# A change to a kernel

A Trainium2 kernel in Tile for eight cores. Each change is traced through the code before it is run; then its result is given, and at the end why.

## The reference

~~~python
import math
import jax, jax.numpy as jnp
from jax import lax
import numpy as np
D_MODEL = 2048
BATCH = 1
SEQ = 256
DEPTH = 1
D_PLE = 256
D_MIX = D_MODEL
POOL_WIDTH = D_MIX // 2
POOL_GROUPS = 4
POOL_GC = POOL_WIDTH // POOL_GROUPS
POOL_WINDOWS = (2, 4, 8, 16)
ATTN_HEADS = 8
HEAD_DIM = 128
ATTN_WIDTH = ATTN_HEADS * HEAD_DIM
IDX_HEADS = 16
IDX_DIM = 64
TOPK_MAX = 256
N_BUCKETS = 32
MAX_DISTANCE = 128
D_FF = 5632
CONV_WIDTH = 3
Q_BLOCK = 128
EPS = 1e-6
IN_SIZES = (POOL_WIDTH, ATTN_WIDTH, ATTN_WIDTH, ATTN_WIDTH,
            IDX_HEADS * IDX_DIM, IDX_DIM, IDX_HEADS)
D_IN = sum(IN_SIZES)
kernel_name = "hymba_pool_dsa_convffn_ple"
def rmsnorm(x, g):
    xf = x.astype(jnp.float32)
    y = xf * lax.rsqrt(jnp.mean(xf * xf, axis=-1, keepdims=True) + EPS)
    return (y * g.astype(jnp.float32)).astype(x.dtype)
def t5_bucket(dist):
    n = jnp.maximum(dist, 0)
    max_exact = N_BUCKETS // 2
    nf = jnp.maximum(n, 1).astype(jnp.float32)
    large = max_exact + (jnp.log(nf / max_exact) / math.log(MAX_DISTANCE / max_exact)
                         * (N_BUCKETS - max_exact)).astype(jnp.int32)
    large = jnp.minimum(large, N_BUCKETS - 1)
    return jnp.where(n < max_exact, n, large)
def pool_mixer(u, w_pool, pool_scale):
    B, S, _ = u.shape
    uf = u.astype(jnp.float32).reshape(B, S, POOL_GROUPS, POOL_GC)
    cs0 = jnp.concatenate([jnp.zeros((B, 1, POOL_GROUPS, POOL_GC), jnp.float32),
                           jnp.cumsum(uf, axis=1)], axis=1)
    t = jnp.arange(S)
    means = []
    for g, w in enumerate(POOL_WINDOWS):
        lo = jnp.maximum(t + 1 - w, 0)
        wsum = cs0[:, t + 1, g] - cs0[:, lo, g]
        count = (t + 1 - lo).astype(jnp.float32)
        means.append(wsum / count[None, :, None])
    pooled = (jnp.stack(means, axis=2) - uf).astype(u.dtype)
    y = jnp.einsum('bsgc,gcd->bsgd', pooled, w_pool).reshape(B, S, POOL_WIDTH)
    return y * pool_scale
def dsa_attention(q, k, v, q_idx, k_idx, w_idx, rel_bias):
    B, S = q.shape[0], q.shape[1]
    topk = min(TOPK_MAX, S // 4)
    nb = S // Q_BLOCK
    s_pos = jnp.arange(S)
    idx_scale = (IDX_HEADS ** -0.5) * (IDX_DIM ** -0.5)
    k_idx_f = k_idx.astype(jnp.float32)
    def to_blocks(a):
        return a.reshape(B, nb, Q_BLOCK, *a.shape[2:]).swapaxes(0, 1)
    gather = jax.vmap(lambda kb, ib: kb[ib])
    def one_block(args):
        blk, qb, qib, wb = args
        t_pos = blk * Q_BLOCK + jnp.arange(Q_BLOCK)
        dots = jnp.einsum('bqhd,bsd->bhqs', qib.astype(jnp.float32), k_idx_f)
        score = jnp.einsum('bqh,bhqs->bqs', wb.astype(jnp.float32) * idx_scale,
                           jax.nn.relu(dots))
        causal = s_pos[None, :] <= t_pos[:, None]
        score = jnp.where(causal[None], score, -jnp.inf)
        _, sel = lax.top_k(score, topk)
        k_sel = gather(k, sel)
        v_sel = gather(v, sel)
        dist = t_pos[None, :, None] - sel
        valid = dist >= 0
        bias = rel_bias[t5_bucket(dist)].astype(jnp.float32)
        logits = (jnp.einsum('bqhd,bqkhd->bhqk', qb.astype(jnp.float32),
                             k_sel.astype(jnp.float32)) * (HEAD_DIM ** -0.5)
                  + bias.transpose(0, 3, 1, 2))
        logits = jnp.where(valid[:, None], logits, -jnp.inf)
        probs = jax.nn.softmax(logits, axis=-1)
        out = jnp.einsum('bhqk,bqkhd->bqhd', probs, v_sel.astype(jnp.float32))
        return out.astype(q.dtype)
    outs = lax.map(one_block, (jnp.arange(nb), to_blocks(q), to_blocks(q_idx), to_blocks(w_idx)))
    return outs.swapaxes(0, 1).reshape(B, S, ATTN_HEADS * HEAD_DIM)
def conv_ffn(h, w_up, conv_w, conv_b, w_down):
    S = h.shape[1]
    u = h @ w_up
    upad = jnp.pad(u, ((0, 0), (CONV_WIDTH - 1, 0), (0, 0)))
    uc = sum(upad[:, j:j + S] * conv_w[j] for j in range(CONV_WIDTH)) + conv_b
    gate, val = jnp.split(uc, 2, axis=-1)
    return (jax.nn.silu(gate) * val) @ w_down
def setup_float32(seed: int = 0) -> dict:
    key = jax.random.key(0)
    ks = jax.random.split(key, 20)
    f32 = jnp.float32
    nrm = lambda k, shape, scale: jax.random.normal(k, shape, f32) * scale
    return {
        "x": nrm(ks[0], (BATCH, SEQ, D_MODEL), 1.0),
        "p": nrm(ks[1], (DEPTH, BATCH, SEQ, D_PLE), 1.0),
        "g_mix": 1.0 + nrm(ks[2], (DEPTH, D_MODEL), 0.02),
        "w_in": nrm(ks[3], (DEPTH, D_MODEL, D_IN), D_MODEL ** -0.5),
        "w_pool": nrm(ks[4], (DEPTH, POOL_GROUPS, POOL_GC, POOL_GC), POOL_GC ** -0.5),
        "pool_scale": 1.0 + nrm(ks[5], (DEPTH, POOL_WIDTH), 0.02),
        "rel_bias": nrm(ks[6], (N_BUCKETS, ATTN_HEADS), 0.5),
        "w_out": nrm(ks[7], (DEPTH, D_MIX, D_MODEL), D_MIX ** -0.5),
        "g_ffn": 1.0 + nrm(ks[8], (DEPTH, D_MODEL), 0.02),
        "w_up": nrm(ks[9], (DEPTH, D_MODEL, 2 * D_FF), D_MODEL ** -0.5),
        "conv_w": 1.0 / CONV_WIDTH + nrm(ks[10], (DEPTH, CONV_WIDTH, 2 * D_FF), 0.2),
        "conv_b": nrm(ks[11], (DEPTH, 2 * D_FF), 0.01),
        "w_down": nrm(ks[12], (DEPTH, D_FF, D_MODEL), D_FF ** -0.5),
        "g_ple": 1.0 + nrm(ks[13], (DEPTH, D_MODEL), 0.02),
        "w_ple_gate": nrm(ks[14], (DEPTH, D_MODEL, D_MODEL), D_MODEL ** -0.5),
        "w_ple_proj": nrm(ks[15], (DEPTH, D_PLE, D_MODEL), D_PLE ** -0.5),
        "g_final": 1.0 + nrm(ks[16], (D_MODEL,), 0.02),
    }
def reference_float32(x, p, g_mix, w_in, w_pool, pool_scale, rel_bias, w_out, g_ffn, w_up,
              conv_w, conv_b, w_down, g_ple, w_ple_gate, w_ple_proj, g_final):
    B, S, _ = x.shape
    offs = np.cumsum((0,) + IN_SIZES).tolist()
    for i in range(DEPTH):
        h = rmsnorm(x, g_mix[i])
        proj = h @ w_in[i]
        u_pool, q, k, v, q_idx, k_idx, w_idx = [proj[..., offs[j]:offs[j + 1]]
                                                 for j in range(len(IN_SIZES))]
        pool_out = pool_mixer(u_pool, w_pool[i], pool_scale[i])
        attn_out = dsa_attention(q.reshape(B, S, ATTN_HEADS, HEAD_DIM),
                                 k.reshape(B, S, ATTN_HEADS, HEAD_DIM),
                                 v.reshape(B, S, ATTN_HEADS, HEAD_DIM),
                                 q_idx.reshape(B, S, IDX_HEADS, IDX_DIM),
                                 k_idx, w_idx, rel_bias)
        x = x + jnp.concatenate([pool_out, attn_out], axis=-1) @ w_out[i]
        x = x + conv_ffn(rmsnorm(x, g_ffn[i]), w_up[i], conv_w[i], conv_b[i], w_down[i])
        gate = jax.nn.sigmoid(rmsnorm(x, g_ple[i]) @ w_ple_gate[i])
        x = x + (p[i] @ w_ple_proj[i]) * gate
    return rmsnorm(x, g_final)
_drawn_inputs = setup_float32
def setup_float32(seed=0):
    import zlib
    import numpy as np
    out = dict(_drawn_inputs(seed))
    spreads = {}
    factors = {'g_mix': 2.865,
     'pool_scale': 5.534,
     'g_ffn': 8.0,
     'conv_b': 22.703,
     'g_ple': 64.0,
     'g_final': 8.433}
    for name, (base, spread) in spreads.items():
        noise = np.random.default_rng([zlib.crc32(name.encode()), seed]).standard_normal(out[name].shape)
        drawn = base * np.exp(spread * noise) if base else spread * noise
        out[name] = __import__('jax').numpy.asarray(drawn.astype(out[name].dtype))
    for name, factor in factors.items():
        out[name] = (out[name] * factor).astype(out[name].dtype)
    return out
def setup_inputs():
    return {k: jnp.asarray(v).astype(jnp.bfloat16) for k, v in setup_float32(0).items()}
def reference(**inputs):
    out = reference_float32(**{k: v.astype(jnp.float32) for k, v in inputs.items()})
    return jax.tree.map(lambda v: v.astype(jnp.bfloat16), out)
~~~

## The kernel

This version passes the check below. Parts that the changes do not touch are left out, as marked.

~~~python
import math
import numpy as np
import concourse.bass as bass
from concourse import mybir
from concourse.replica_groups import get_cc_xor_peer_info
BF = mybir.dt.bfloat16
FH = mybir.dt.float16
F32 = mybir.dt.float32
AF = mybir.ActivationFunctionType
ALU = mybir.AluOpType
AX = mybir.AxisListType
C = ("core_a", "core_b", "hbm")
G = [list(range(8))]
NEG = -1e30
SENT = -3e38
EPS = 1e-6
def input_shard_spec():
    return {
        "w_pool": (None, ("core_a", "core_b"), None, None),
        "pool_scale": (None, C),
        "rel_bias": (None, C),
        "w_out": (None, None, C),
        "g_ffn": (None, C),
        "w_down": (None, None, C),
        "g_ple": (None, C),
        "w_ple_gate": (None, None, C),
        "w_ple_proj": (None, None, C),
        "g_final": (C,),
    }
def _t5_bucket(n):
    n = np.maximum(n, 0)
    nf = np.maximum(n, 1).astype(np.float32)
    large = 16 + (np.log(nf / np.float32(16)) / np.float32(math.log(8.0)) * np.float32(16)).astype(np.int32)
    large = np.minimum(large, 31)
    return np.where(n < 16, n, large)
def _bf(a):
    import ml_dtypes
    return np.ascontiguousarray(a.astype(np.float32).astype(ml_dtypes.bfloat16))
def _consts():
    ident = np.eye(128)
    m = np.arange(128)
    e = (m[:, None] % 32 == np.arange(32)[None, :]).astype(np.float32)
# ... lines 43 to 65 left out
def kernel(tc, ins, outs):
    nc = tc.nc
    import contextlib
    with contextlib.ExitStack() as st:
        sb = st.enter_context(tc.sbuf_pool(name="sb", bufs=1))
        psA = st.enter_context(tc.psum_pool(name="psA", bufs=4))
        psB = st.enter_context(tc.psum_pool(name="psB", bufs=1))
        E = mybir.EngineType
        with tc.manual_schedule(engines={E.PE, E.Activation, E.DVE, E.SP}):
            _body(tc, nc, ins, outs, sb, psA, psB)
def _body(tc, nc, ins, outs, sb, psA, psB):
# ... lines 77 to 80 left out
    def T(shape, dt, name, tag=None):
        return sb.tile(shape, dt, name=name, tag=tag or name)
    def mm(out, lhsT, rhs, start, stop):
        return nc.tensor.matmul(out, lhsT=lhsT, rhs=rhs, start=start, stop=stop)
    class Block:
        def __init__(self, stream, outs):
            self.ctx = tc.collective(replica_groups=G, shared_outs=outs, sems=len(outs), stream=stream)
            self.cc = self.ctx.__enter__()
            self.left = list(self.cc.sems)
        def __call__(self, dst, src, pat, kind="repeat", **sizes):
            r = self.left.pop(0)
            n = self.cc.remote_dma_broadcast_einops(dst, src, remote_sem=r, sizes=sizes or None, **{kind: pat})
            self.cc.wait_inc(r, n, acquire=[dst])
            if not self.left:
                self.ctx.__exit__(None, None, None)
            return self.cc.last_trigger
    def to_peer(blk, dst, src):
        r = blk.left.pop(0)
        n = set()
        for arm in tc.SwitchCoreId((mybir.EngineType.Pool,), n=128):
            peer = get_cc_xor_peer_info(arm.logical, 1, node_id_4=arm.node_id_4)
            blk.cc.remote_dma(dst, src, remote_sem=r, pid=peer.peer_pid, routing_id=peer.peer_routing_id,
                              dma_engine_mask=peer.peer_dma_mask)
            n.add(bin(peer.peer_dma_mask).count("1"))
        (n,) = n
        blk.cc.wait_inc(r, n, acquire=[dst])
    chain = []
    def bulk(out, in_, depth=4, after=None):
        i = nc.sync.dma_start(out=out, in_=in_)
        deps = [chain[-depth]] if len(chain) >= depth else []
        for d in deps + ([after] if after is not None else []):
            tc.add_manual_dep(i.ins, d.ins.name, mybir.DependencyInfo(
                mybir.DependencyClass.Sync, mybir.DependencyReason.DATA), reason="pace")
        chain.append(i)
        return i
    def parts(t, src, n=2, after=None):
        s = 16 // n
        for i in range(n):
            bulk(t[:, s * i:s * i + s], src[:, s * i:s * i + s], after=after if i == 0 else None)
    xtok = T([128, 2, 2048], BF, "xtok", "big0")
    x2d = ins["x"][0].rearrange("(a p) c -> p a c", p=128)
    rows = T([16, 128], BF, "rows")
    rows2 = T([16, 128], BF, "rows2")
    csh = T([128, 548], BF, "csh")
    rel1 = T([32, 1], BF, "rel1")
    nc.scalar.dma_start(out=csh[:, 0:160], in_=d_sh[:, 0:160])
    nc.scalar.dma_start(out=rows[0:16], in_=ins["g_mix"][0].rearrange("(k p) -> k p", p=128))
    for j in range(4):
        nc.sync.dma_start(out=xtok[:, :, 512 * j:512 * j + 512], in_=x2d[:, :, 512 * j:512 * j + 512])
    pid = nc.sync.partition_id()
    mhalf = T([128, 2], F32, "mhalf")
    nc.vector.memset(mhalf[:], -0.5)
    junk = T([128, 2], F32, "junk")
    nc.scalar.copy(junk[:], mhalf[:])
    win = ins["w_in"][0].rearrange("(k p) c -> p k c", p=128)
    wqi = T([128, 8, 256], BF, "wqi", "h0")
    src = win[:, bass.ds((pid % 2) * 8, 8), bass.ds((pid // 2) * 256 + 4096, 256)]
    for i in range(2):
        nc.sync.dma_start(out=wqi[:, 4 * i:4 * i + 4], in_=src[:, 4 * i:4 * i + 4])
    ident = csh[:, 0:128]
    esel = csh[:, 128:160]
    onehot = csh[0:32, 160:416]
    blk = csh[64:80, 416:544].rearrange("h (j n) -> h j n", j=4)
    hsel = csh[0:16, 544:548]
    wki = T([128, 16, 80], BF, "wki", "wki")
    for i in range(2):
        bulk(wki[:, 8 * i:8 * i + 8], win[:, 8 * i:8 * i + 8, 5120:5200])
    nc.sync.dma_start(out=csh[0:80, 160:548], in_=d_sh[0:80, 160:548])
    nc.sync.dma_start(out=rel1[:], in_=ins["rel_bias"][:, :])
    cm = T([32, 256], BF, "cm")
    nc.sync.dma_start(out=cm[:], in_=d_cm[bass.ds(pid, 1)].rearrange("r p s -> (r p) s"))
    wrm = T([128, 256], BF, "wrm", "frow")
    nc.vector.memset(wrm[:], 1.0)
    nc.gpsimd.memset(rows2[:], 0.0)
    ones_f = T([128, 128], F32, "ones_f")
    nc.vector.memset(ones_f[:], 1.0)
    ones_b = T([128, 1], BF, "ones_b")
    nc.vector.memset(ones_b[:], 1.0 / 2048)
    relf = T([32, 128], BF, "relf")
    uts = [T([128, 258], F32, f"u{i}") for i in range(4)]
    for i in range(4):
        nc.gpsimd.memset(uts[i][:, 0:2], 0.0)
    swap = T([64, 64], F32, "swap")
    for h in range(2):
        nc.gpsimd.tensor_copy(swap[:, 32 * h:32 * h + 32], ident[0:64, 32 - 32 * h:64 - 32 * h])
    pid_g = nc.gpsimd.partition_id()
    nc.gpsimd.dma_start(out=rows2[0:2], in_=ins["g_ffn"][0].rearrange("(k p) -> k p", p=128))
    nc.gpsimd.dma_start(out=rows2[2:4], in_=ins["g_ple"][0].rearrange("(k p) -> k p", p=128))
    nc.gpsimd.dma_start(out=rows2[4:5], in_=ins["pool_scale"][:, :])
    crow = T([4, 2, 704], BF, "crow")
    for gv in range(2):
        nc.gpsimd.dma_start(out=crow[0:3, gv], in_=ins["conv_w"][0][:, bass.ds(pid_g * 704 + gv * 5632, 704)])
        nc.gpsimd.dma_start(out=crow[3:4, gv], in_=ins["conv_b"][:, bass.ds(pid_g * 704 + gv * 5632, 704)])
    ps_wrm = psB.tile([128, 256], F32, name="ps_wrm", tag="small")
    def warm(n):
        for _ in range(n):
            mm(ps_wrm[:], wrm[:, 0:128], wrm[:], True, True)
    pid_t = nc.tensor.partition_id()
    warm(6)
    wrm2 = T([128, 1], F32, "wrm2")
    gps = psB.tile([128, 16], BF, name="gps", tag="lg")
    gcol = T([128, 16], F32, "gcol")
    gcol2 = T([128, 16], F32, "gcol2")
# ... lines 184 to 186 left out
    def in_order(i, prev):
        tc.add_manual_dep(i.ins, prev.ins.name, mybir.DependencyInfo(
            mybir.DependencyClass.NoSync, mybir.DependencyReason.SCHED_ONLY), reason="order")
        return i
    def rstd_from(ms, name, after=None):
        r = T([128, ms.shape[-1]], F32, name)
        i = nc.gpsimd.tensor_tensor(out=r[:], in0=ms, in1=mhalf[:, 0:ms.shape[-1]], op=ALU.pow)
        if after is not None:
            in_order(i, after)
        return r
    def eps_slot(shape, name, eps=EPS):
        t = T(shape, F32, name)
        nc.gpsimd.memset(t[:, 8] if len(shape) == 3 and shape[1] == 9 else t[:, :, 4], eps)
        return t
    def diag(r, name, act=False):
        dg = T([128, 2, 128], F32, name + "_dg")
        for a in range(2):
            if act:
                nc.scalar.activation(dg[:, a], ident, AF.Copy, scale=r[:, a:a + 1])
            else:
                nc.vector.tensor_scalar(out=dg[:, a], in0=ident, scalar1=r[:, a:a + 1], scalar2=None, op0=ALU.mult)
        return dg
    def bcast_row(dg, name):
        ps = psB.tile([128, 256], F32, name=name + "_ps", tag="small")
        mm(ps[:], ones_f[:], dg[:].rearrange("p a t -> p (a t)"), True, True)
        o = T([128, 256], F32, name)
        nc.vector.tensor_copy(o[:], ps[:])
        return o
    U0 = (0, 128, 320, 448, 576)
    hT = T([128, 16, 256], FH, "hT", "big1")
    sqj = T([128, 8, 512], BF, "sqj", "big2")
    ss4 = eps_slot([128, 2, 5], "ss4")
    for j in range(4):
        ps_t4 = psA.tile([128, 4, 256], BF, name="ps_t4", tag="mm")
        for i in range(4):
            for a in range(2):
                k = 4 * j + i
                nc.tensor.transpose(ps_t4[:, i, 128 * a:128 * a + 128], xtok[:, a, 128 * k:128 * k + 128], ident)
        if j == 1:
            pid_v = nc.vector.partition_id()
        if j == 0:
            nc.tensor.transpose(gps[:], rows[0:16], ident[0:16, 0:16])
            nc.vector.tensor_copy(gcol[:], gps[:])
        def ev_dve(k, n):
            nc.vector.tensor_tensor(out=hT[:, k:k + n], in0=ps_t4[:, k % 4:k % 4 + n],
                                    in1=gcol[:, k:k + n].unsqueeze(2).to_broadcast([128, n, 256]), op=ALU.mult)
        if j % 2 == 0:
            ev_dve(4 * j, 2)
            ev_dve(4 * j + 2, 2)
        else:
            for k in range(4 * j, 4 * j + 4):
                nc.scalar.activation(hT[:, k], ps_t4[:, k % 4], AF.Copy, scale=gcol[:, k:k + 1])
    def square(a, hh, eng):
        xs = xtok[:, a, 512 * hh:512 * hh + 512]
        if eng == "act":
            nc.scalar.activation(sqj[:, 4 * a + hh], xs, AF.Square, scale=2048.0 ** -0.5, accum_out=ss4[:, a, hh:hh + 1])
        else:
            nc.vector.scalar_tensor_tensor(out=sqj[:, 4 * a + hh], in0=xs, scalar=1.0 / 2048, in1=xs, op0=ALU.mult, op1=ALU.mult,
                                           accum_out=ss4[:, a, hh:hh + 1])
    ps_qi = [psB.tile([128, 256], F32, name=f"ps_qi{cb}", tag=f"acc{cb}") for cb in range(2)]
    g2ps = psB.tile([128, 16], BF, name="g2ps", tag="lg")
    nc.tensor.transpose(g2ps[:], rows2[:], ident[0:16, 0:16])
    warm(2)
    nc.scalar.copy(wrm2[:], ps_wrm[:, 0:1])
    pid_a = nc.scalar.partition_id()
    square(0, 0, "act")
    for hh in range(3):
        square(1, hh, "dve")
        if hh == 0:
            nc.vector.tensor_copy(gcol2[:], g2ps[:])
    hown = hT[:, bass.ds((pid_t % 2) * 8, 8), :]
    for k in range(8):
        for cb in range(2):
            t_qi = mm(ps_qi[cb][:], wqi[:, k, 128 * cb:128 * cb + 128], hown[:, k], k == 0, k == 7)
    qiS = T([128, 8, 2, 2, 16], FH, "qiS")
    nc.vector.tensor_copy(qiS[:, :, 0].rearrange("f s a p -> f a s p"), ps_qi[0][:].rearrange("f (a s p) -> f a s p", a=2, s=8))
    nc.scalar.copy(qiS[:, :, 1].rearrange("f s a p -> f a s p"), ps_qi[1][:].rearrange("f (a s p) -> f a s p", a=2, s=8))
    square(0, 1, "act")
    square(0, 2, "act")
    square(1, 3, "dve")
    square(0, 3, "dve")
    ss1 = T([128, 2], F32, "ss1")
    nc.vector.reduce_sum(ss1[:], ss4[:], axis=AX.X)
    r1 = rstd_from(ss1[:], "r1")
    qi2 = T([128, 8, 2, 32], FH, "qi2")
    msk = T([128, 2, 256], BF, "msk")
    poolT = T([128, 8, 256], BF, "poolT", "pt")
    attT = T([128, 2, 8, 128], BF, "attT", "h4")
    kqrecv, vyrecv = (T([128, 2, 256], FH, n + "recv") for n in ("kq", "vy"))
    ex1 = Block("a", [qi2[:], kqrecv[:], msk[:], vyrecv[:], poolT[:], attT[:, 0], attT[:, 1]])
    ex1(qi2[:].rearrange("f r c n -> f r (c n)"), qiS[:].rearrange("f s c a p -> f (s c a p)"),
             "R f (S n) -> S f R n", "rearrange", n=64)
    nc.gpsimd.tensor_copy(relf[0:32], rel1[:].to_broadcast([32, 128]))
    own_t = (pid_t % 2) * 128
    peer_t = (1 - pid_t % 2) * 128
    wu, wk, wq, wv = (T([128, 8, 256], BF, n, t) for n, t in (("wu", "big3"), ("wk", "h2"), ("wq", "h1"), ("wv", "h3")))
    for w, c0 in ((wu, 0), (wk, 2048), (wq, 1024), (wv, 3072)):
        src = win[:, bass.ds((pid % 2) * 8, 8), bass.ds((pid // 2) * 256 + c0, 256)]
        for i in range(2):
            bulk(w[:, 4 * i:4 * i + 4], src[:, 4 * i:4 * i + 4], after=t_qi if c0 == 0 and i == 1 else None)
    ps_ki = psA.tile([80, 256], F32, name="ps_ki", tag="mm")
    for k in range(16):
        mm(ps_ki[:], wki[:, k], hT[:, k], k == 0, k == 15)
    ps_f = psB.tile([128, 2, 256], F32, name="ps_f", tag="lg")
    mm(ps_f[:, 0], relf[:], onehot, True, True)
    ps_u = [psB.tile([128, 256], F32, name="ps_u", tag="small"), None]
    def pool_u(a, k0, k1):
        for k in range(k0, k1):
            mm(ps_u[a][:], hown[:, k, 128 * a:128 * a + 128], wu[:, k], k == 0, k == 7)
    pool_u(0, 0, 2)
    frow = T([128, 511], BF, "frow")
    nc.vector.memset(frow[:, 256:511], NEG)
    kiT = [T([64 + 64 * i, 256], FH, f"kiT{i}") for i in range(2)]
    r1B = T([128, 256], F32, "r1B")
    wsel2 = T([16, 4, 2, 16], FH, "wsel2")
    nc.scalar.activation(kiT[0][0:64], ps_ki[0:64], AF.Copy, scale=1.0 / 32)
    nc.scalar.activation(kiT[1][64:128], ps_ki[0:64], AF.Copy, scale=1.0 / 32)
    qi = T([128, 2, 4, 32], FH, "qi")
    qv = qi2[:].rearrange("f (j h) c n -> f h c j n", h=2)
    nc.vector.tensor_tensor(out=qi[:], in0=qv[:, 0], in1=qv[:, 1], op=ALU.add)
    wrow = ps_ki[64:80].rearrange("h (a s p) -> h a s p", a=2, s=8)[:, :, bass.ds(pid_v, 1), :].rearrange("h a s p -> h s a p")
    nc.vector.tensor_tensor(out=wsel2[:].rearrange("h j a p -> h j a p"), in0=wrow.to_broadcast([16, 4, 2, 16]),
                            in1=blk.rearrange("h j (a p) -> h j a p", a=2), op=ALU.mult)
    dg1 = diag(r1, "r1")
    rl_t = T([128, 4, 256], FH, "rl_t")
    ps_sc = psB.tile([32, 256], F32, name="ps_sc", tag="acc0")
    pss = []
    for cb in range(2):
        for par in range(2):
            ps_d = psA.tile([128, 256], F32, name="ps_d", tag="mm")
            mm(ps_d[:], qi[64 * par:64 * par + 64, cb].rearrange("f j n -> f (j n)"), kiT[par][64 * par:64 * par + 64], True, True)
            pss.append(ps_d)
    ps_w = psB.tile([128, 4], F32, name="ps_w", tag="acc1")
    mm(ps_w[:], wsel2[:].rearrange("h j a p -> h (j a p)"), hsel, True, True)
    pool_u(0, 2, 4)
    mm(ps_f[:, 1], ones_f[:], dg1[:].rearrange("p a t -> p (a t)"), True, True)
    mm(ps_sc[:], ident[0:32, 0:32], cm[:], True, False)
    for g in range(4):
        if g == 1:
            nc.vector.tensor_scalar(out=rl_t[:, g], in0=pss[g][:], scalar1=0.0, scalar2=None, op0=ALU.max)
        else:
            nc.scalar.activation(rl_t[:, g], pss[g][:], AF.Relu)
    ew = T([128, 4, 32], FH, "ew")
    nc.vector.tensor_tensor(out=ew[:], in0=esel.unsqueeze(1).to_broadcast([128, 4, 32]),
                            in1=ps_w[:].unsqueeze(2).to_broadcast([128, 4, 32]), op=ALU.mult)
    nc.scalar.copy(r1B[:], ps_f[:, 1])
    for g in (0, 1, 2, 3):
        mm(ps_sc[:], ew[:, g], rl_t[:, g], False, g == 3)
    nc.scalar.copy(frow[:, 0:256], ps_f[:, 0])
    fdram = nc.dram_tensor("fdram", [66048], BF)
# ... lines 337 to 348 left out
        src = scw if i else sc
# ... lines 350 to 352 left out
    ps_sw = psB.tile([64, 64], F32, name="ps_sw", tag="acc1")
    def feat(ps, w, c, stop):
        ops = []
        for k in range(8):
            ops.append(mm(ps, w[:, k, bass.ds(c, 128)], hown[:, k], k == 0, stop and k == 7))
        return ops
    kqpeer = T([128, 2, 256], FH, "kqpeer")
    for i, w in enumerate((wk, wq)):
        ps_kp = psA.tile([128, 256], F32, name="ps_kp", tag="mm")
        feat(ps_kp[:], w, peer_t, True)
        nc.scalar.copy(kqpeer[:, i], ps_kp[:])
    to_peer(ex1, kqrecv[:], kqpeer[:])
    ut = T([128, 2, 256], FH, "ut")
    for a in range(2):
        if a == 0:
            pool_u(0, 4, 8)
        else:
            ps_u[1] = psA.tile([128, 256], F32, name="ps_u", tag="mm")
            pool_u(1, 0, 8)
        nc.scalar.activation(ut[:, a], ps_u[a][:], AF.Copy, scale=r1[:, a:a + 1])
    vypeer = T([128, 2, 256], FH, "vypeer")
    plT = T([128, 2, 256], FH, "plT")
    ps_v = []
    for a in range(2):
        ps_v.append(psA.tile([128, 256], F32, name="ps_v", tag="mm"))
        for k in range(8):
            mm(ps_v[a][:], hown[:, k, 128 * a:128 * a + 128], wv[:, k], k == 0, k == 7)
            if (a, k) == (1, 1):
                mm(ps_sw[:], swap[:], srt[:], True, True)
        if a == 0:
            for cb in range(2):
                ps_p = psA.tile([128, 256], F32, name="ps_p", tag="mm")
# ... lines 385 to 388 left out
    ps_yp = psA.tile([128, 256], F32, name="ps_yp", tag="mm")
    for cb in range(2):
        mm(ps_yp[:], wpl[:, cb, bass.ds(peer_t, 128)], plT[:, cb], cb == 0, cb == 1)
    t_vy = nc.scalar.copy(vypeer[:, 1], ps_yp[:])
    ps_ko = psB.tile([128, 256], F32, name="ps_ko", tag="small")
    ps_qo = psB.tile([128, 256], F32, name="ps_qo", tag="lg")
# ... lines 395 to 419 left out
        src = fdram[off:off + 510 * 128].rearrange("(p j) -> p j", j=510)[:, 0:256]
# ... lines 421 to 424 left out
    SEG = {(0, 0): (0, 320, 256), (1, 0): (0, 256, 0), (0, 1): (320, 704, 1024), (1, 1): (256, 704, 576)}
    def wup_load(b, gv, seg, lo=0, hi=8, after=None):
        c0, c1, pos = SEG[gv, seg]
        n = 2 if seg else 4
        for i in range(lo, hi, n):
            bulk(wup[:, b, i:i + n, pos:pos + c1 - c0],
                 wup_src[:, b, i:i + n, bass.ds(pid * 704 + gv * 5632 + c0, c1 - c0)], after=after)
            after = None
# ... lines 433 to 440 left out
    def wdt_load():
        r = next(wdt_parts)
        nc.sync.dma_start(out=wdt[16 * r:16 * r + 16], in_=wdt_src[r, 256:320].rearrange("(a p) c -> p a c", p=16))
# ... lines 444 to 452 left out
    ps_y = psA.tile([128, 256], F32, name="ps_y", tag="mm")
    for cb in range(2):
# ... lines 455 to 458 left out
    ps_pt = psA.tile([128, 2, 256], BF, name="ps_pt", tag="mm")
# ... lines 460 to 463 left out
    ps_l = [psB.tile([128, 256], F32, name=f"ps_l{a}", tag=("acc1", "acc0")[a]) for a in range(2)]
# ... lines 465 to 474 left out
    P = [T([128, 256], BF, f"P{a}") for a in range(2)]
    nmx, ssum, rinv = ([T([128, 1], F32, f"{n}{a}") for a in range(2)] for n in ("nmx", "ssum", "rinv"))
    vt = [T([128, 128], BF, f"vt{a}") for a in range(2)]
    PT = [T([128, 128 + 128 * a], BF, f"PT{a}") for a in range(2)]
# ... lines 479 to 481 left out
    def value(a):
        nc.vector.scalar_tensor_tensor(out=vt[a][:], in0=ps_v[a][:, bass.ds((pid_v % 2) * 128, 128)], scalar=r1[:, a:a + 1],
                                       in1=vyrecv[:, 0, 128 * a:128 * a + 128], op0=ALU.mult, op1=ALU.add)
    def normal(a):
        n = 128 + 128 * a
        nc.vector.reciprocal(rinv[a][:], ssum[a][:])
        nc.vector.tensor_scalar(out=P[a][:, 0:n], in0=P[a][:, 0:n], scalar1=rinv[a][:, 0:1], scalar2=None, op0=ALU.mult)
# ... lines 489 to 492 left out
    ps_c = psA.tile([128, 11, 4], BF, name="ps_c", tag="mm")
# ... lines 494 to 497 left out
    ps_e = psA.tile([128, 2, 256], F32, name="ps_e", tag="mm")
# ... lines 499 to 507 left out
    def prob(a):
        ps_t = psB.tile([128, 1 + a, 128], BF, name="ps_t", tag=("small", "lg")[a])
        for c in range(1 + a):
            nc.tensor.transpose(ps_t[:, c], P[a][:, 128 * c:128 * c + 128], ident)
        nc.scalar.copy(PT[a][:], ps_t[:].rearrange("p c t -> p (c t)"))
    def attend(a):
        ps_o = psA.tile([128, 128], F32, name="ps_o", tag="mm")
        for c in range(1 + a):
            i = mm(ps_o[:], vt[c][:], PT[a][:, 128 * c:128 * c + 128], c == 0, c == a)
        nc.vector.tensor_copy(aT[a][:], ps_o[:])
        ex1(attT[:, a], aT[a][:], "R p f -> S p R f")
        return i
    prob(0)
    ps_x = [psB.tile([128, n], F32, name=f"ps_x{i}", tag=t) for i, (n, t) in enumerate(((128, "acc0"), (128, "small"), (256, "acc1")))]
    xreg = ((0, slice(0, 128)), (0, slice(128, 256)), (1, slice(0, 256)))
    tok = lambda a: slice(128 * a, 128 * a + 128)
    xown = xtok[:, :, bass.ds(pid_t * 256, 256)]
    def pooled(i, r0, r1):
        b, t = xreg[i]
        for r in range(r0, r1):
            mm(ps_x[i][:], wo[:, r, 128 * b:128 * b + 128], poolT[:, r, t], False, False)
    mm(ps_x[0][:], xown[:, 0, 0:128], ident, True, False)
    for a in range(2):
        mm(ps_x[2][:, tok(a)], xown[:, a, 128:256], ident, a == 0, False)
    prob(1)
    mm(ps_x[1][:], xown[:, 1, 0:128], ident, True, False)
    pooled(0, 0, 5)
    attend(0)
# ... lines 536 to 542 left out
    x1a0 = T([128, 2, 8, 128], BF, "x1a0", "x1a0")
    x1a1 = T([128, 8, 256], BF, "x1a1", "x1a1")
# ... lines 545 to 548 left out
    def x1_out(i):
        b, t = xreg[i]
        nc.vector.tensor_scalar(out=x1g[:, b, t], in0=ps_x[i][:], scalar1=gffn(b), scalar2=None, op0=ALU.mult)
        ex2(x1a0[:, i] if i < 2 else x1a1[:], x1g[:, b, t], "R p f -> S p R f")
        nc.scalar.activation(sq1[:, b, t], ps_x[i][:], AF.Square)
        nc.scalar.copy(x1[:, b, t], ps_x[i][:])
# ... lines 555 to 565 left out
    def local_stats(sq, name):
        ps = psB.tile([128, 2], F32, name=name + "_ps", tag="small")
        for a in range(2):
            for b in range(2):
                mm(ps[:, a:a + 1], sq[:, b, 128 * a:128 * a + 128], ones_b[:], b == 0, b == 1)
        s = T([128, 2], F32, name + "_s")
        stat_mm.append(nc.vector.tensor_copy(s[:], ps[:]))
        return s
    trig = []
    def gather_stats(ex, sall, s, name):
        trig.append(ex(sall[:, 0:8], s, "R p f -> S p R f"))
        tot = T([128, s.shape[-1]], F32, name + "_tot")
        nc.vector.reduce_sum(tot[:], sall[:].rearrange("p r f -> p f r"), axis=AX.X)
        return rstd_from(tot[:], name)
    hloc = T([128, 6, 256], BF, "hloc")
    hall = [T([128, 8, 256], BF, f"hall{i}", f"h{i}") for i in range(5)]
    htail = T([128, 4, 256], BF, "htail", "pt")
    def up_w(u, b, r):
        if u == 10:
            return wup[:, b, r, 512:640]
        hb, gv = divmod(u, 2)
        c0, _, pos = SEG[gv, int(hb >= 2)]
        return wup[:, b, r, bass.ds(pos + U0[hb] - c0, 128)]
    ups = {}
    def up_half(u, b, halves=None):
        if b == 0:
            if u not in ups:
                ups[u] = psA.tile([128, 256], F32, name="ps_up", tag="mm")
            for a in range(2) if halves is None else halves:
                for r in range(8):
                    mm(ups[u][:, tok(a)], up_w(u, b, r), x1a0[:, a, r], a == 0 and r == 0, False)
        else:
            for r in range(8):
                mm(ups[u][:], up_w(u, b, r), x1a1[:, r], False, r == 7)
    res = {}
    tail_op = []
    ORDER = (0, 1, 2, 3, 4, 6, 8, 5, 7, 9, 10)
    wcol = lambda u, j: cwt[:, (u % 2) * 5 + u // 2 if u < 10 else 10, j:j + 1]
    accs = {}
    def post_a(u):
        uu = uts[ORDER.index(u) % 4]
        nc.vector.tensor_tensor(out=uu[:, 2:258], in0=ups[u][:], in1=r2B[:], op=ALU.mult)
        a = sb.tile([128, 256], F32, name="a", tag="a", bufs=4)
        nc.scalar.activation(a[:], uu[:, 2:258], AF.Identity, bias=wcol(u, 3), scale=wcol(u, 2))
        accs[u] = a
    def post_b(u):
# ... lines 612 to 614 left out
        if u < 10:
            stt(a[:], uu[:, 0:256], wcol(u, 0), a[:])
            if u % 2 == 0:
                sg = sb.tile([128, 256], BF, name="sg", tag="sg", bufs=4)
# ... lines 619 to 624 left out
        else:
            sg = sb.tile([128, 256], BF, name="sg", tag="sg", bufs=4)
# ... lines 627 to 632 left out
    def post(u):
        post_a(u)
        if u > 0:
            post_b(ORDER[ORDER.index(u) - 1])
# ... lines 637 to 678 left out
    x2t0 = T([128, 8, 256], BF, "x2t0", "x1a0")
    x2t1 = T([128, 2, 8, 128], BF, "x2t1", "x1a1")
# ... lines 681 to 683 left out
    ps_dn = [psB.tile([128, 128], F32, name="ps_dn0", tag="acc0"), psB.tile([128, 128], F32, name="ps_dn1", tag="lg"),
             psB.tile([128, 128], F32, name="ps_dn2", tag="acc1"), psA.tile([128, 128], F32, name="ps_dn3", tag="mm")]
    dreg = tuple((b, slice(128 * a, 128 * a + 128)) for a in range(2) for b in range(2))
    def dn(i, hb):
        b, t = dreg[i]
        for r in range(8 if hb < 5 else 4):
            if hb < 5:
                mm(ps_dn[i][:], wdn[:, hb, r, 128 * b:128 * b + 128], hall[hb][:, r, t], hb == 0 and r == 0, False)
            else:
                mm(ps_dn[i][:], wdt[:, r, 128 * b:128 * b + 128], htail[:, r, t], False, r == 3)
    def dn_out(i):
        b, t = dreg[i]
        return nc.vector.scalar_tensor_tensor(out=x2g[:, i // 2, b], in0=ps_dn[i][:], scalar=gple(b), in1=x1gp[:, b, t], op0=ALU.mult, op1=ALU.add)
    def x2_out(i):
        b, t = dreg[i]
        nc.vector.tensor_tensor(out=x2[:, b, t], in0=ps_dn[i][:], in1=x1[:, b, t], op=ALU.add)
        nc.scalar.activation(sq2[:, b, t], x2[:, b, t], AF.Square)
# ... lines 701 to 712 left out
    def half_stats(a):
        ps = psB.tile([128, 1], F32, name="r3_ps", tag="small")
        for b in range(2):
            mm(ps[:], sq2[:, b, tok(a)], ones_b[:], b == 0, b == 1)
        o = T([128, 1], F32, f"r3_s{a}")
        nc.vector.tensor_copy(o[:], ps[:])
        return o
    identf = T([128, 128], F32, "identf")
    nc.gpsimd.tensor_copy(identf[:], ident)
    ps_x2 = []
    def x2_tok(a):
        ps_x2.append(psB.tile([128, 256], F32, name="ps_x2", tag=("lg", "small")[a]))
        for b in range(2):
            nc.tensor.transpose(ps_x2[a][:, 128 * b:128 * b + 128], x2[:, b, tok(a)], identf[:])
    ps_g = [psA.tile([128, 128], F32, name="ps_g", tag="mm") for _ in range(4)]
    greg = tuple((a, tok(c)) for a in range(2) for c in range(2))
    def gate(i, b, r0=0, r1=8):
        a, c = greg[i]
        for r in range(r0, r1):
            w = x2t0[:, r, tok(b)] if a == 0 else x2t1[:, b, r]
            mm(ps_g[i][:], w, wg[:, 2 * r + b, c], b == 0 and r == 0, b == 1 and r == 7)
    for hb in (2, 3, 4):
        dn(2, hb)
    s2a = half_stats(0)
    trig.append(ex4(sall3[0][:, 0:8], s2a[:], "R p f -> S p R f"))
    dn(2, 5)
    dn_out(2)
    ex4(x2t1[:, 0], x2g[:, 1, 0], "R p f -> S p R f")
    x2_out(2)
    for hb in (2, 3, 4, 5):
# ... lines 743 to 746 left out
    r3 = []
    def total3(a, after=None):
        tot = T([128, 1], F32, f"r3{a}_tot")
        nc.vector.reduce_sum(tot[:], sall3[a][:].rearrange("p r f -> p f r"), axis=AX.X)
        r3.append(rstd_from(tot[:], f"r3{a}", after))
# ... lines 752 to 767 left out
    x3 = [T([128, 128], F32, f"x3{i}", t) for i, t in enumerate(("kqpeer", "x3b", "x3c", "x3d"))]
    x3g = T([128, 2, 256], BF, "x3g", "ut")
    s3 = T([128, 4], F32, "s3")
    oall = T([128, 4, 8, 128], BF, "oall", "big1")
    sall4 = [eps_slot([128, 9, 2], f"sall4{a}", 1024 * EPS) for a in range(2)]
    tc.hold_ready_signals(G, trig[-1].ins, stream="o")
    ex5 = Block("o", [sall4[0][:, 0:8], sall4[1][:, 0:8]] + [oall[:, i] for i in range(4)])
    ofin = T([128, 2, 8, 256], BF, "ofin", "big2")
    o2d = outs[0][0].rearrange("(a p) (r f) -> p a r f", p=128, r=8)
    r4, tot = [], []
    def gated(i):
        a, c = greg[i]
        nc.vector.tensor_tensor(out=gt[i][:], in0=gt[i][:], in1=ple[:, a, c], op=ALU.mult)
    def summed(i):
        a, c = greg[i]
        nc.vector.tensor_tensor(out=x3[i][:], in0=gt[i][:], in1=ps_x2[a][:, c], op=ALU.add)
    def squares(i):
        jk = sb.tile([128, 128], BF, name="jk", tag="jk", bufs=2)
        nc.scalar.activation(jk[:], x3[i][:], AF.Square, accum_out=s3[:, i:i + 1])
    def weighted(i):
        a, c = greg[i]
        nc.vector.tensor_tensor(out=x3g[:, a, c], in0=x3[i][:], in1=gfs[:, c], op=ALU.mult)
    def scaled(a, r0, r1):
        o = ofin[:, a, r0:r1]
        nc.vector.tensor_scalar(out=o.rearrange("p r (c f) -> p r c f", c=2),
                                in0=oall[:, 2 * a:2 * a + 2, r0:r1].rearrange("p c r f -> p r c f"),
                                scalar1=r4[a][:, 0:1], scalar2=None, op0=ALU.mult)
        nc.sync.dma_start(out=o2d[:, a, r0:r1], in_=o)
    def sig(i):
        nc.scalar.activation(gt[i][:], ps_g[i][:], AF.Sigmoid, scale=r3[greg[i][0]][:, 0:1])
    def total(a):
        tot = T([128, 1], F32, f"r4{a}_tot")
        nc.vector.reduce_sum(tot[:], sall4[a][:].rearrange("p r f -> p (r f)"), axis=AX.X)
        if a == 0:
            r4.append(rstd_from(tot[:], f"r4{a}", last[-1]))
        else:
            rt = T([128, 1], F32, "r41_rt")
            nc.scalar.activation(rt[:], tot[:], AF.Sqrt)
            r4.append(rt)
    def inverted():
        r = T([128, 1], F32, "r41")
        nc.vector.reciprocal(r[:], r4[1][:])
        r4[1] = r
    last = [trig[-1]]
    def send(i):
        a, c = greg[i]
        last.append(in_order(ex5(oall[:, i], x3g[:, a, c], "R p f -> S p R f"), last[-1]))
    def send_stats(a):
        last.append(in_order(ex5(sall4[a][:, 0:8], s3[:, 2 * a:2 * a + 2], "R p f -> S p R f"), last[-1]))
# ... lines 817 to 854 left out
~~~

## The check

Each version is built for the chip and then run in the instruction-level simulator with its race detector on. The run must end, and the outputs must be finite and agree with the reference within bounds. A version can fail by a data race, a semaphore race, a deadlock, NaN or inf, wrong values, a read of memory that it has not written, or a refusal by the build. The simulator fills memory that was never written with NaN and refuses most reads of bytes that still belong to an earlier tile. Tile gives a tile its slot at its first write; tiles of one tag take their slots in the order in which the code first writes them, while other ready work may be reordered; a deadlock over slots is found when the kernel is built.

## Change 1, to the kernel above

~~~diff
--- before.py
+++ after.py
@@ -10,22 +10,26 @@
 ALU = mybir.AluOpType
 AX = mybir.AxisListType
 C = ("core_a", "core_b", "hbm")
+H = ("hbm", "core_a", "core_b")
 G = [list(range(8))]
 NEG = -1e30
 SENT = -3e38
 EPS = 1e-6
 def input_shard_spec():
     return {
+        "x": (None, None, "hbm"),
+        "g_mix": (None, "hbm"),
+        "w_in": (None, "hbm", None),
         "w_pool": (None, ("core_a", "core_b"), None, None),
         "pool_scale": (None, C),
         "rel_bias": (None, C),
-        "w_out": (None, None, C),
-        "g_ffn": (None, C),
-        "w_down": (None, None, C),
-        "g_ple": (None, C),
-        "w_ple_gate": (None, None, C),
-        "w_ple_proj": (None, None, C),
-        "g_final": (C,),
+        "w_out": (None, None, H),
+        "g_ffn": (None, H),
+        "w_down": (None, None, H),
+        "g_ple": (None, H),
+        "w_ple_gate": (None, None, H),
+        "w_ple_proj": (None, None, H),
+        "g_final": (H,),
     }
 def _t5_bucket(n):
     n = np.maximum(n, 0)
@@ -33,6 +37,8 @@
     large = 16 + (np.log(nf / np.float32(16)) / np.float32(math.log(8.0)) * np.float32(16)).astype(np.int32)
     large = np.minimum(large, 31)
     return np.where(n < 16, n, large)
+def _rank(f):
+    return f % 4 * 2 + f // 4
 def _bf(a):
     import ml_dtypes
     return np.ascontiguousarray(a.astype(np.float32).astype(ml_dtypes.bfloat16))
@@ -117,24 +123,26 @@
         s = 16 // n
         for i in range(n):
             bulk(t[:, s * i:s * i + s], src[:, s * i:s * i + s], after=after if i == 0 else None)
-    xtok = T([128, 2, 2048], BF, "xtok", "big0")
+    xtok = T([128, 2, 1024], BF, "xtok", "big0")
     x2d = ins["x"][0].rearrange("(a p) c -> p a c", p=128)
-    rows = T([16, 128], BF, "rows")
+    rows = T([8, 128], BF, "rows")
     rows2 = T([16, 128], BF, "rows2")
     csh = T([128, 548], BF, "csh")
     rel1 = T([32, 1], BF, "rel1")
+    nc.scalar.dma_start(out=rows[0:8], in_=ins["g_mix"][0].rearrange("(k p) -> k p", p=128))
     nc.scalar.dma_start(out=csh[:, 0:160], in_=d_sh[:, 0:160])
-    nc.scalar.dma_start(out=rows[0:16], in_=ins["g_mix"][0].rearrange("(k p) -> k p", p=128))
     for j in range(4):
-        nc.sync.dma_start(out=xtok[:, :, 512 * j:512 * j + 512], in_=x2d[:, :, 512 * j:512 * j + 512])
+        nc.sync.dma_start(out=xtok[:, :, 256 * j:256 * j + 256], in_=x2d[:, :, 256 * j:256 * j + 256])
+    win = ins["w_in"][0].rearrange("(k p) c -> p k c", p=128)
+    wki = T([128, 8, 80], BF, "wki", "wki")
+    nc.sync.dma_start(out=wki[:], in_=win[:, :, 5120:5200])
     pid = nc.sync.partition_id()
     mhalf = T([128, 2], F32, "mhalf")
     nc.vector.memset(mhalf[:], -0.5)
     junk = T([128, 2], F32, "junk")
     nc.scalar.copy(junk[:], mhalf[:])
-    win = ins["w_in"][0].rearrange("(k p) c -> p k c", p=128)
     wqi = T([128, 8, 256], BF, "wqi", "h0")
-    src = win[:, bass.ds((pid % 2) * 8, 8), bass.ds((pid // 2) * 256 + 4096, 256)]
+    src = win[:, :, bass.ds((pid // 2) * 256 + 4096, 256)]
     for i in range(2):
         nc.sync.dma_start(out=wqi[:, 4 * i:4 * i + 4], in_=src[:, 4 * i:4 * i + 4])
     ident = csh[:, 0:128]
@@ -142,9 +150,6 @@
     onehot = csh[0:32, 160:416]
     blk = csh[64:80, 416:544].rearrange("h (j n) -> h j n", j=4)
     hsel = csh[0:16, 544:548]
-    wki = T([128, 16, 80], BF, "wki", "wki")
-    for i in range(2):
-        bulk(wki[:, 8 * i:8 * i + 8], win[:, 8 * i:8 * i + 8, 5120:5200])
     nc.sync.dma_start(out=csh[0:80, 160:548], in_=d_sh[0:80, 160:548])
     nc.sync.dma_start(out=rel1[:], in_=ins["rel_bias"][:, :])
     cm = T([32, 256], BF, "cm")
@@ -154,6 +159,8 @@
     nc.gpsimd.memset(rows2[:], 0.0)
     ones_f = T([128, 128], F32, "ones_f")
     nc.vector.memset(ones_f[:], 1.0)
+    kipeer = T([128, 130], F32, "kipeer")
+    nc.gpsimd.memset(kipeer[:], 0.0)
     ones_b = T([128, 1], BF, "ones_b")
     nc.vector.memset(ones_b[:], 1.0 / 2048)
     relf = T([32, 128], BF, "relf")
@@ -213,87 +220,94 @@
         nc.vector.tensor_copy(o[:], ps[:])
         return o
     U0 = (0, 128, 320, 448, 576)
-    hT = T([128, 16, 256], FH, "hT", "big1")
-    sqj = T([128, 8, 512], BF, "sqj", "big2")
-    ss4 = eps_slot([128, 2, 5], "ss4")
-    for j in range(4):
-        ps_t4 = psA.tile([128, 4, 256], BF, name="ps_t4", tag="mm")
+    hT = T([128, 8, 256], FH, "hT", "big1")
+    sqj = T([128, 4, 512], BF, "sqj", "big2")
+    ss4 = T([128, 2, 2], F32, "ss4")
+    ps_t4 = []
+    for j in range(2):
+        ps_t4.append(psA.tile([128, 4, 256], BF, name="ps_t4", tag="mm"))
         for i in range(4):
             for a in range(2):
                 k = 4 * j + i
-                nc.tensor.transpose(ps_t4[:, i, 128 * a:128 * a + 128], xtok[:, a, 128 * k:128 * k + 128], ident)
-        if j == 1:
-            pid_v = nc.vector.partition_id()
+                nc.tensor.transpose(ps_t4[j][:, i, 128 * a:128 * a + 128], xtok[:, a, 128 * k:128 * k + 128], ident)
         if j == 0:
-            nc.tensor.transpose(gps[:], rows[0:16], ident[0:16, 0:16])
-            nc.vector.tensor_copy(gcol[:], gps[:])
-        def ev_dve(k, n):
-            nc.vector.tensor_tensor(out=hT[:, k:k + n], in0=ps_t4[:, k % 4:k % 4 + n],
+            nc.tensor.transpose(gps[:, 0:8], rows[0:8], ident[0:8, 0:8])
+    def ev(k, n=0):
+        ps = ps_t4[k // 4]
+        if n:
+            nc.vector.tensor_tensor(out=hT[:, k:k + n], in0=ps[:, k % 4:k % 4 + n],
                                     in1=gcol[:, k:k + n].unsqueeze(2).to_broadcast([128, n, 256]), op=ALU.mult)
-        if j % 2 == 0:
-            ev_dve(4 * j, 2)
-            ev_dve(4 * j + 2, 2)
         else:
-            for k in range(4 * j, 4 * j + 4):
-                nc.scalar.activation(hT[:, k], ps_t4[:, k % 4], AF.Copy, scale=gcol[:, k:k + 1])
-    def square(a, hh, eng):
+            nc.scalar.activation(hT[:, k], ps[:, k % 4], AF.Copy, scale=gcol[:, k:k + 1])
+    def square(a, hh):
         xs = xtok[:, a, 512 * hh:512 * hh + 512]
-        if eng == "act":
-            nc.scalar.activation(sqj[:, 4 * a + hh], xs, AF.Square, scale=2048.0 ** -0.5, accum_out=ss4[:, a, hh:hh + 1])
+        if a == 0:
+            nc.scalar.activation(sqj[:, hh], xs, AF.Square, scale=2048.0 ** -0.5, accum_out=ss4[:, a, hh:hh + 1])
         else:
-            nc.vector.scalar_tensor_tensor(out=sqj[:, 4 * a + hh], in0=xs, scalar=1.0 / 2048, in1=xs, op0=ALU.mult, op1=ALU.mult,
+            nc.vector.scalar_tensor_tensor(out=sqj[:, 2 + hh], in0=xs, scalar=1.0 / 2048, in1=xs, op0=ALU.mult, op1=ALU.mult,
                                            accum_out=ss4[:, a, hh:hh + 1])
+    nc.vector.tensor_copy(gcol[:, 0:8], gps[:, 0:8])
+    square(0, 0)
+    ev(0, 2)
+    ev(2)
+    ev(3)
+    square(1, 0)
+    ev(4, 2)
+    ev(6)
+    ev(7)
+    square(0, 1)
+    square(1, 1)
+    sso = kipeer[:, 128:130]
+    nc.vector.reduce_sum(sso, ss4[:], axis=AX.X)
+    pid_v = nc.vector.partition_id()
+    ps_ki = psA.tile([80, 256], F32, name="ps_ki", tag="mm")
+    for k in range(8):
+        mm(ps_ki[:], wki[:, k], hT[:, k], k == 0, k == 7)
+    nc.scalar.copy(kipeer[0:80, 0:128].bitcast(FH), ps_ki[:])
     ps_qi = [psB.tile([128, 256], F32, name=f"ps_qi{cb}", tag=f"acc{cb}") for cb in range(2)]
+    for k in range(8):
+        for cb in range(2):
+            t_qi = mm(ps_qi[cb][:], wqi[:, k, 128 * cb:128 * cb + 128], hT[:, k], k == 0, k == 7)
+    hown = hT
     g2ps = psB.tile([128, 16], BF, name="g2ps", tag="lg")
     nc.tensor.transpose(g2ps[:], rows2[:], ident[0:16, 0:16])
-    warm(2)
+    nc.vector.tensor_copy(gcol2[:], g2ps[:])
     nc.scalar.copy(wrm2[:], ps_wrm[:, 0:1])
     pid_a = nc.scalar.partition_id()
-    square(0, 0, "act")
-    for hh in range(3):
-        square(1, hh, "dve")
-        if hh == 0:
-            nc.vector.tensor_copy(gcol2[:], g2ps[:])
-    hown = hT[:, bass.ds((pid_t % 2) * 8, 8), :]
-    for k in range(8):
-        for cb in range(2):
-            t_qi = mm(ps_qi[cb][:], wqi[:, k, 128 * cb:128 * cb + 128], hown[:, k], k == 0, k == 7)
     qiS = T([128, 8, 2, 2, 16], FH, "qiS")
     nc.vector.tensor_copy(qiS[:, :, 0].rearrange("f s a p -> f a s p"), ps_qi[0][:].rearrange("f (a s p) -> f a s p", a=2, s=8))
     nc.scalar.copy(qiS[:, :, 1].rearrange("f s a p -> f a s p"), ps_qi[1][:].rearrange("f (a s p) -> f a s p", a=2, s=8))
-    square(0, 1, "act")
-    square(0, 2, "act")
-    square(1, 3, "dve")
-    square(0, 3, "dve")
-    ss1 = T([128, 2], F32, "ss1")
-    nc.vector.reduce_sum(ss1[:], ss4[:], axis=AX.X)
-    r1 = rstd_from(ss1[:], "r1")
     qi2 = T([128, 8, 2, 32], FH, "qi2")
     msk = T([128, 2, 256], BF, "msk")
     poolT = T([128, 8, 256], BF, "poolT", "pt")
     attT = T([128, 2, 8, 128], BF, "attT", "h4")
     kqrecv, vyrecv = (T([128, 2, 256], FH, n + "recv") for n in ("kq", "vy"))
-    ex1 = Block("a", [qi2[:], kqrecv[:], msk[:], vyrecv[:], poolT[:], attT[:, 0], attT[:, 1]])
+    kirecv = T([128, 130], F32, "kirecv")
+    ex1 = Block("a", [kirecv[:], qi2[:], kqrecv[:], msk[:], vyrecv[:], poolT[:], attT[:, 0], attT[:, 1]])
+    to_peer(ex1, kirecv[:], kipeer[:])
     ex1(qi2[:].rearrange("f r c n -> f r (c n)"), qiS[:].rearrange("f s c a p -> f (s c a p)"),
              "R f (S n) -> S f R n", "rearrange", n=64)
+    ss1 = T([128, 2], F32, "ss1")
+    nc.vector.scalar_tensor_tensor(out=ss1[:], in0=sso, scalar=EPS, in1=kirecv[:, 128:130], op0=ALU.add, op1=ALU.add)
+    r1 = rstd_from(ss1[:], "r1")
     nc.gpsimd.tensor_copy(relf[0:32], rel1[:].to_broadcast([32, 128]))
     own_t = (pid_t % 2) * 128
     peer_t = (1 - pid_t % 2) * 128
     wu, wk, wq, wv = (T([128, 8, 256], BF, n, t) for n, t in (("wu", "big3"), ("wk", "h2"), ("wq", "h1"), ("wv", "h3")))
     for w, c0 in ((wu, 0), (wk, 2048), (wq, 1024), (wv, 3072)):
-        src = win[:, bass.ds((pid % 2) * 8, 8), bass.ds((pid // 2) * 256 + c0, 256)]
+        src = win[:, :, bass.ds((pid // 2) * 256 + c0, 256)]
         for i in range(2):
-            bulk(w[:, 4 * i:4 * i + 4], src[:, 4 * i:4 * i + 4], after=t_qi if c0 == 0 and i == 1 else None)
-    ps_ki = psA.tile([80, 256], F32, name="ps_ki", tag="mm")
-    for k in range(16):
-        mm(ps_ki[:], wki[:, k], hT[:, k], k == 0, k == 15)
+            bulk(w[:, 4 * i:4 * i + 4], src[:, 4 * i:4 * i + 4], after=t_qi if c0 == 2048 and i == 0 else None)
     ps_f = psB.tile([128, 2, 256], F32, name="ps_f", tag="lg")
     mm(ps_f[:, 0], relf[:], onehot, True, True)
     ps_u = [psB.tile([128, 256], F32, name="ps_u", tag="small"), None]
     def pool_u(a, k0, k1):
         for k in range(k0, k1):
             mm(ps_u[a][:], hown[:, k, 128 * a:128 * a + 128], wu[:, k], k == 0, k == 7)
-    pool_u(0, 0, 2)
+    pool_u(0, 0, 8)
+    ps_ki = psA.tile([80, 256], F32, name="ps_ks", tag="mm")
+    mm(ps_ki[:], ident[0:80, 0:80], kipeer[0:80, 0:128].bitcast(FH), True, False)
+    mm(ps_ki[:], ident[0:80, 0:80], kirecv[0:80, 0:128].bitcast(FH), False, True)
     frow = T([128, 511], BF, "frow")
     nc.vector.memset(frow[:, 256:511], NEG)
     kiT = [T([64 + 64 * i, 256], FH, f"kiT{i}") for i in range(2)]
@@ -318,7 +332,6 @@
             pss.append(ps_d)
     ps_w = psB.tile([128, 4], F32, name="ps_w", tag="acc1")
     mm(ps_w[:], wsel2[:].rearrange("h j a p -> h (j a p)"), hsel, True, True)
-    pool_u(0, 2, 4)
     mm(ps_f[:, 1], ones_f[:], dg1[:].rearrange("p a t -> p (a t)"), True, True)
     mm(ps_sc[:], ident[0:32, 0:32], cm[:], True, False)
     for g in range(4):
@@ -365,7 +378,7 @@
     ut = T([128, 2, 256], FH, "ut")
     for a in range(2):
         if a == 0:
-            pool_u(0, 4, 8)
+            pass
         else:
             ps_u[1] = psA.tile([128, 256], F32, name="ps_u", tag="mm")
             pool_u(1, 0, 8)
@@ -521,7 +534,7 @@
     ps_x = [psB.tile([128, n], F32, name=f"ps_x{i}", tag=t) for i, (n, t) in enumerate(((128, "acc0"), (128, "small"), (256, "acc1")))]
     xreg = ((0, slice(0, 128)), (0, slice(128, 256)), (1, slice(0, 256)))
     tok = lambda a: slice(128 * a, 128 * a + 128)
-    xown = xtok[:, :, bass.ds(pid_t * 256, 256)]
+    xown = xtok[:, :, bass.ds((pid_t // 2) * 256, 256)]
     def pooled(i, r0, r1):
         b, t = xreg[i]
         for r in range(r0, r1):
@@ -593,10 +606,10 @@
                 ups[u] = psA.tile([128, 256], F32, name="ps_up", tag="mm")
             for a in range(2) if halves is None else halves:
                 for r in range(8):
-                    mm(ups[u][:, tok(a)], up_w(u, b, r), x1a0[:, a, r], a == 0 and r == 0, False)
+                    mm(ups[u][:, tok(a)], up_w(u, b, r), x1a0[:, a, _rank(r)], a == 0 and r == 0, False)
         else:
             for r in range(8):
-                mm(ups[u][:], up_w(u, b, r), x1a1[:, r], False, r == 7)
+                mm(ups[u][:], up_w(u, b, r), x1a1[:, _rank(r)], False, r == 7)
     res = {}
     tail_op = []
     ORDER = (0, 1, 2, 3, 4, 6, 8, 5, 7, 9, 10)
@@ -729,7 +742,7 @@
     def gate(i, b, r0=0, r1=8):
         a, c = greg[i]
         for r in range(r0, r1):
-            w = x2t0[:, r, tok(b)] if a == 0 else x2t1[:, b, r]
+            w = x2t0[:, _rank(r), tok(b)] if a == 0 else x2t1[:, b, _rank(r)]
             mm(ps_g[i][:], w, wg[:, 2 * r + b, c], b == 0 and r == 0, b == 1 and r == 7)
     for hb in (2, 3, 4):
         dn(2, hb)
@@ -768,11 +781,11 @@
     x3 = [T([128, 128], F32, f"x3{i}", t) for i, t in enumerate(("kqpeer", "x3b", "x3c", "x3d"))]
     x3g = T([128, 2, 256], BF, "x3g", "ut")
     s3 = T([128, 4], F32, "s3")
-    oall = T([128, 4, 8, 128], BF, "oall", "big1")
+    oall = T([128, 4, 8, 128], BF, "oall")
     sall4 = [eps_slot([128, 9, 2], f"sall4{a}", 1024 * EPS) for a in range(2)]
     tc.hold_ready_signals(G, trig[-1].ins, stream="o")
     ex5 = Block("o", [sall4[0][:, 0:8], sall4[1][:, 0:8]] + [oall[:, i] for i in range(4)])
-    ofin = T([128, 2, 8, 256], BF, "ofin", "big2")
+    ofin = T([128, 2, 8, 256], BF, "ofin")
     o2d = outs[0][0].rearrange("(a p) (r f) -> p a r f", p=128, r=8)
     r4, tot = [], []
     def gated(i):
@@ -790,7 +803,7 @@
     def scaled(a, r0, r1):
         o = ofin[:, a, r0:r1]
         nc.vector.tensor_scalar(out=o.rearrange("p r (c f) -> p r c f", c=2),
-                                in0=oall[:, 2 * a:2 * a + 2, r0:r1].rearrange("p c r f -> p r c f"),
+                                in0=oall[:, 2 * a:2 * a + 2, _rank(r0):_rank(r1 - 1) + 1:2].rearrange("p c r f -> p r c f"),
                                 scalar1=r4[a][:, 0:1], scalar2=None, op0=ALU.mult)
         nc.sync.dma_start(out=o2d[:, a, r0:r1], in_=o)
     def sig(i):
~~~

### Trace

1. Hunks in order.
- Spec: adds H=(hbm,core_a,core_b); shards x, g_mix and w_in on hbm; moves seven weights from C to H; adds `_rank`.
- Loads: xtok [128,2,1024], rows [8,128], wki [128,8,80] as a plain SP DMA, `src` without the row offset.
- New tile kipeer [128,130] F32, memset on GpSimd.
- hT and sqj halved; ss4 [128,2,2] without the eps slot; two ps_t4 banks (tag mm), each read by DVE and ACT; ps_ki accumulates over 8; `hown = hT`; the second warm removed.
- ex1 gains kirecv, an eighth output and semaphore; ss1 comes from both halves; `after=t_qi` moves to wk; pool_u(0) becomes one run of 8; a second ps_ki (ps_ks) sums the halves.
- xown index; `_rank` in up_half, gate and scaled; oall and ofin get their own tags.

2. Is hbm really the low bit of pid? In the passing code a C-sharded w_out goes with `xown = ... pid_t * 256`, so pid = 4·core_a + 2·core_b + hbm. w_pool on (core_a,core_b) agrees with `pid // 2`. With H, the shard index is f = 4·(pid%2) + pid//2. `_rank(f)` = f%4*2+f//4 gives 0,2,4,6,1,3,5,7, which inverts it: f=5 gives 3, and pid 3 gives 4+1=5. The mapping is a correct inverse.

3. Residual columns. Core pid owns global columns 256f, which lie in hbm half pid%2 at offset 256·(pid//2). xtok holds that half, and `(pid_t // 2) * 256` ranges over 0..768, so the last slice ends at 1024. In bounds and the right channels.

4. Which contractions see permuted channels? x1a0 and x1a1 are gathered by sender rank, while w_up row block r is channel block r. `x1a0[:, a, _rank(r)]` and `x1a1[:, _rank(r)]` fetch block r from its owner; unit 10 goes through the same up_half. x2t0 and x2t1 get `_rank(r)` in gate, against `wg[:, 2 * r + b, c]`. Down uses hall[hb][:, r], whose blocks follow `pid*704` and do not move. poolT and attT follow w_in columns and w_pool by pid//2, and their order into wo is unchanged. pool_scale stays C, 128 values at pid·128, matching the pool output slice. g_ffn, g_ple, g_final and the ple projection are all H, local to the same 256 channels. Nothing is left in the old order in printed lines.

5. scaled: for r0=0, r1=4 the slice is 0:7:2 = 0,2,4,6; for 4..8 it is 1:8:2 = 1,3,5,7. Both have 4 entries, in f order, matching `o`. For (0,8) it would be 0:8:2, four entries against eight. The calls lie in lines 817-854, left out; a call that crosses 4 would break. Not settled by printed lines.

6. First phase, shapes. x is [256,1024] locally. Four DMAs of 256 columns fill xtok. j=0 transposes columns 0..511 into bank ps_t4[0], j=1 512..1023 into ps_t4[1], each 4·256·2 = 2048 bytes. gps[:,0:8] is transposed from 8 rows, and gcol[:,0:8] is copied before any ev; ev reads up to gcol[:,7:8]. ev covers k = 0-1 (DVE), 2, 3 (ACT), 4-5 (DVE), 6, 7 (ACT): all eight blocks of hT.

7. DVE and ACT now read one ps_t4 bank. Does this collide? The Trainium skill's PSUM page says ScalarE-read with VectorE-read on one bank and quadrant raises PSUM_COLLISION. Both accesses go through the same tile objects, and Tile orders same-bank accesses by two engines within a tensor. No explicit synchronisation was removed, so the pair is ordered and only slower.

8. Statistics. Accumulators write ss4[:,0,0], [:,0,1] on ACT and [:,1,0], [:,1,1] on DVE, each sum/2048. `reduce_sum(sso, ...)` yields the [128,2] half sums in kipeer columns 128:130. ss1 = (sso + EPS) + kirecv[:,128:130]: one EPS, both halves. The old eps slot is replaced correctly, and pow reads ss1 with mhalf. Two SBUF inputs both start at partition 0.

9. kipeer bytes: 130·4. GpSimd zeroes all; ACT writes [0:80, 0:128] viewed as 256 fp16; DVE writes 128:130. The remote copy sends all 128 partitions, so rows 80..127 are zeros, not unwritten bytes. kirecv is whole after the copy. No later writer touches kipeer.

10. ps_ks: ident[0:80,0:80] with a [80,256] fp16 moving operand, start then stop, M=80. Mixed bf16 and fp16 operands already occur in `mm(ps_qi..., wqi, hown)`. The output is [80,256] fp32, 1 KiB in one bank. kiT reads rows 0:64 and wrow 64:80 under the rebound name. Two fp16 roundings near magnitude 2 cost under 1e-3 each, comparable to the rounding of qiS and kiT. Selection could move for near ties only.

11. PSUM slots of mm: t4_0, t4_1, ki, ks, d0..d3 fall on 0,1,2,3,0,1,2,3. d2 waits for the kipeer copy (ACT, early); d3 waits for kiT and wsel2. wsel2 on DVE stands behind ss1 and qi, which wait only on remote arrivals, not on d3. No cycle. Tag small: ps_wrm is read by wrm2 on ACT after the kipeer copy, then ps_u[0] is written. Tag lg: gps, then g2ps after gcol, then ps_f after gcol2. gcol2 on DVE precedes qiS and needs only the g2ps transpose.

12. Can the exchange deadlock? to_peer needs the kipeer copy, which needs ps_ki, hT and wki, plus reduce_sum; all stand before any wait on kirecv. DVE ss1 waits for the peer's send, which needs the same early work there. PE reaches ps_ks after pool_u(0,0,8), which needs wu. SP issues wu without t_qi, then wk waits on t_qi, a matmul whose inputs wqi and hT were requested earlier. Nothing circles back.

13. Semaphore counts. ex1 has eight outputs; the calls are to_peer(kirecv), qi2, to_peer(kqrecv), msk, vyrecv, poolT and two attT. Eight pops, and the final one is a `__call__`, so the context closes. to_peer now comes first in the block, ahead of any broadcast; how the builder places the ready wait in the switch arms is not printed, and the Trainium skill does not say. All cores list the same outputs in the same order.

14. Removed blocks. The second warm carries no wait. pool_u(0,4,8) is replaced by the full run, so ps_u[0] has k=0..7 before ut reads it. The chain loses two entries, and the first four bulk loads run unpaced, with no data dependence on pacing; wki consumers depend on its own DMA.

15. oall and ofin take 8192 bytes each in new tags, so sharing with hT and sqj ends; kipeer and kirecv add about 1 KiB. big0, big1, big2 and wki shrink if nothing larger shares them. The total cannot be formed, since wup, wo, wdn and wg are partly left out.

16. Weighing: no printed line gives a fault. The riskiest new access is kirecv, closed by `blk.cc.wait_inc(r, n, acquire=[dst])` and the zeroing memset of kipeer. Remaining doubts are the unseen scaled calls, SBUF space and the first-position peer send. The forecast is that it passes.

Verdict before the run: it passes the check (chance of passing: 77 in 100).

### Result

The version passed the check.

## Why change 1 passed

A near version produced NaN or inf:

~~~text
concourse.bass_interp.WorkerFailure: Worker process crashed during simulation: 5 (exit code 1), 6 (exit code 1), 7 (exit code 1)
Worker 5 raised bass_rust.NonfiniteError: kipeer_136 has 7 nan elements, 0.021033653846153848%
(The other workers' errors are in this exception's `raised`, and on stderr.)
~~~

From that version to this one (the hunks that bear on the fault; 3 others are left out):

~~~diff
--- before.py
+++ after.py
@@ -160,5 +160,5 @@
     ones_f = T([128, 128], F32, "ones_f")
     nc.vector.memset(ones_f[:], 1.0)
-    kipeer = T([128, 260], FH, "kipeer")
+    kipeer = T([128, 130], F32, "kipeer")
     nc.gpsimd.memset(kipeer[:], 0.0)
     ones_b = T([128, 1], BF, "ones_b")
@@ -258,5 +258,5 @@
     square(0, 1)
     square(1, 1)
-    sso = kipeer[:, 256:260].bitcast(F32)
+    sso = kipeer[:, 128:130]
     nc.vector.reduce_sum(sso, ss4[:], axis=AX.X)
     pid_v = nc.vector.partition_id()
@@ -264,5 +264,5 @@
     for k in range(8):
         mm(ps_ki[:], wki[:, k], hT[:, k], k == 0, k == 7)
-    nc.scalar.copy(kipeer[0:80, 0:256], ps_ki[:])
+    nc.scalar.copy(kipeer[0:80, 0:128].bitcast(FH), ps_ki[:])
     ps_qi = [psB.tile([128, 256], F32, name=f"ps_qi{cb}", tag=f"acc{cb}") for cb in range(2)]
     for k in range(8):
~~~

The fragile place is the packed tile: `kipeer` carries fp16 index keys and fp32 sums of squares. In the passing version `kipeer = T([128, 130], F32, "kipeer")` keeps the sums in their own type, `sso = kipeer[:, 128:130]`, and the keys enter through `kipeer[0:80, 0:128].bitcast(FH)`.

The near version declared the tile `[128, 260]` FH and wrote the sums through `kipeer[:, 256:260].bitcast(F32)`. Its message counts 7 NaN elements at 0.021033653846153848%; 7 / 33280 gives that figure, and 128 × 260 = 33280. So the check, from the message, judged the tile as fp16 elements: the test goes by the dtype of the view that is read, and a read of the whole tile without a bitcast, as in `to_peer(ex1, kirecv[:], kipeer[:])`, has the declared FH. The likely elements are low halves of the fp32 sums: 256 sums give 256 low halves, and an arbitrary half has exponent bits all ones about once in 32, so about 8 are expected.

The reverse view is safe by the formats: an fp32 word made of two fp16 values has an all-ones exponent only if its upper fp16 already has one, that is, is inf or NaN. Finite keys therefore never read as non-finite fp32. The near version's numbers need not have been wrong; its run on a chip is not run.

The trace in hindsight. The forecast was right, but no step reached the risk that the near run shows. Steps 9 and 16 come nearest: they close the bytes of `kipeer` by the memset and the count, and leave unasked how the bytes read through the view `kipeer[:]` that the send takes. Step 9's "rows 80..127 are zeros" holds for the key columns only: the sums in columns 128:130 fill all 128 rows.

Step 14 is false in "the first four bulk loads run unpaced": `after=t_qi if c0 == 2048 and i == 0` falls on the third, after two for `wu`, as step 12 itself has it; only the depth-4 chain spares the first four.

The pass settles, in the check only, the doubts of steps 5 and 15 on unseen `scaled` calls and space, and of step 13 on the first peer send; there `wait_inc` executes nothing by default, and later accesses to the acquired buffer wait.

To carry over. When a change packs two float types into one tile through `bitcast`, check that no bits written through one type read as NaN or inf in the dtype of any view through which they are read; here fp16 pairs read as F32 are safe, fp32 values read as FH are not.
